# Encoder block: three attention branches, gated merge, SwiGLU feed-forward layer

A Trainium2 kernel in Tile, and a series of changes to it. Each change is traced through the code, then its result is given.

The kernel computes one encoder layer for 256 tokens of width 2048, with fp32 operands split into a float32r high part and a remainder, so that nearly every product is three matmuls accumulated in a PSUM bank. `product` walks one block of 512 columns at a time, while `pair` treats two blocks together and replaces some of their products by a seven-product scheme whose order stands in the `STEPS_` strings. `run` issues loads and splits a few steps ahead of the matmuls and calls `tick()` after each product list; `tick()` lets at most one waiting side job do its next step, such as a normalisation, a transpose or a softmax. Weight buffers cycle through the list `free`, and most activations live in tiles of the `big`, `mid` and `small` pools. Tile orders instructions by the accesses it sees in the order of the code, and inside `run` `InOrder` also keeps program order on the tensor and sync engines and chains the followed vector and scalar instructions.

## The inputs

The reference program's inputs, by name, type and shape:

~~~text
x: float32 [1, 256, 2048]
mem: float32 [1, 256, 2048]
rel_bias: float32 [32, 6]
g_mix: float32 [1, 2048]
w_in: float32 [1, 2048, 10240]
g_qa: float32 [1, 128]
g_ka: float32 [1, 128]
g_qb: float32 [1, 128]
g_kb: float32 [1, 128]
g_mem: float32 [1, 2048]
w_mem_kv: float32 [1, 2048, 1024]
g_qc: float32 [1, 128]
g_kc: float32 [1, 128]
w_br_a: float32 [1, 256, 2048]
w_br_b: float32 [1, 768, 2048]
w_br_c: float32 [1, 512, 2048]
w_o: float32 [1, 2048, 2048]
g_ffn: float32 [1, 2048]
w_ffn_in: float32 [1, 2048, 11264]
w_ffn_out: float32 [1, 5632, 2048]
~~~

## The kernel

This version passes the check below.

~~~python
import math
from contextlib import ExitStack
import numpy as np
import concourse.bass as bass
import concourse.tile as tile
from concourse import mybir
from concourse.masks import make_identity
from concourse._compat import with_exitstack
F32 = mybir.dt.float32
F32R = mybir.dt.float32r
I32 = mybir.dt.int32
AF = mybir.ActivationFunctionType
ALU = mybir.AluOpType
AX = mybir.AxisListType
P = 128
S = 256
T = S // P
D = 2048
KT = D // P
HD = 128
DFF = 5632
NC = 512
KF = DFF // P
PK = 2
AHEAD = 4
HEAD_GAINS = ("qa", "ka", "qb", "kb", "qc", "kc")
HEAD_LAG, SM_LAG, EVAC_LAG, PV_LAG = 5, 6, 3, 2
EPS = 1e-6
SCALE = 1.0 / math.sqrt(HD)
NEG = -1e30
A_HEADS, B_HEADS, B_KV, C_HEADS = 6, 6, 2, 4
DILS = ((64, 1), (64, 4), (64, 16))
BUCKETS, MAX_DIST = 32, 1024
GRID_W, THETA = 64, 10000.0
RELS = 2 * S - 1
_OFF = {"qa": 0, "ka": 6, "va": 12, "qb": 18, "kb": 24, "vb": 26, "qc": 28}
SLOTS = [(s[:2], int(s[2])) for s in """
    qc0 qc1 qc2 qc3  kb0 qb0 qb1 qb2  kb1 qb3 qb4 vb0  qb5 vb1 va0 va2
    ka0 ka2 ka4 qa0  qa2 qa4 ka1 ka3  ka5 qa1 qa3 qa5  va4 va1 va3 va5""".split()]
MEM_SLOTS = [("kc", _i) for _i in range(4)] + [("vc", _i) for _i in range(4)]
STEPS_GATE = [
    ("l0 l1 X0 X1 r0 W0 r1 W1 d4 P0 P1 d5 Y0 Y1 Q0 Q1 Z0 Z1 d6", "D4 H0 D5 H1 D6 D7", "d7"),
    ("l0 l1 X0 . . X1 r0 W0 r1 W1 P0 P1 . Y0 Q0 Q1 Y1", "Z0 Z1 D4 H0 D5 H1 D6 D7", "d4 d5 d6 d7"),
    ("l0 l1 X0 X1 . r0 W0 r1 W1 P0 P1 . Y0 Y1 . Q0 Q1 .", "Z0 Z1 D4 H0 D5 H1 D6 D7", "d4 d5 d6 d7")]
STEPS_O = ("l0 X0 . r0 W0 . P0 Y0 . Q0 .", "Z0 D2 H0 D3 d2 D6 d3 D7 D4 D5", "d6 d7 d4 d5")
STEPS_O2 = ("l0 X0 . r0 W0 . P0 Y0 . Q0 .", "Z0 D2 H0 D3 d2 D4 D5 d3 D6 D7", "d4 d5 d6 d7")
STEPS_FFN0 = ("l0 l1 X0 X1 . r0 W0 . r1 W1 . P0 P1 . Y0 Q0 Q1 Y1", "Z0 Z1 D6 H0 D7 H1 D4 D5", "d6 d7 d4 d5")
STEPS_FFN = ("l0 l1 X0 X1 . r0 W0 r1 W1 P0 P1 . Y0 Y1 . Q0 Q1 .", "Z0 Z1 D4 H0 D5 H1 D6 D7", "d4 d5 d6 d7")
STEPS_LAST = ("l0 l1 X0 X1 . r0 W0 . r1 W1 . P0 P1 . Y0 Q0 Q1 Y1", "Z0 Z1 H0 H1 D4 D5", "d4 d5")
STEPS_LAST2 = ("l0 l1 X0 X1 . r0 W0 r1 W1 P0 P1 . Y0 Q0 Q1 Y1", "Z0 Z1 D4 H0 D5 H1 d4 d5", "")
class InOrder:
    class _Engine:
        def __init__(self, owner, engine):
            self.owner, self.engine = owner, engine
        def __getattr__(self, name):
            op = getattr(self.engine, name)
            def issue(*args, **kw):
                ins = op(*args, **kw)
                if self.owner.on:
                    self.owner.tc.keep_in_program_order(ins)
                return ins
            return issue
    def __init__(self, tc):
        self.tc, self.on, self.before = tc, False, {}
        for name in ("tensor", "sync"):
            setattr(self, name, self._Engine(self, getattr(tc.nc, name)))
        for name in ("vector", "scalar", "gpsimd"):
            setattr(self, name, getattr(tc.nc, name))
    def follow(self, ins):
        if self.on:
            last = self.before.get(ins.ins.engine)
            if last is not None:
                self.tc.add_manual_dep(ins.ins, last, mybir.DependencyInfo(mybir.DependencyClass.NoSync,
                                                                           mybir.DependencyReason.DATA),
                                       reason="follow")
            self.before[ins.ins.engine] = ins.ins.name
@with_exitstack
def encoder_block(ctx: ExitStack, tc: tile.TileContext, a: dict, out: bass.AP):
    nc = InOrder(tc)
    const = ctx.enter_context(tc.tile_pool(name="const", bufs=1))
    small = ctx.enter_context(tc.tile_pool(name="small", bufs=4))
    wp = ctx.enter_context(tc.tile_pool(name="wp", bufs=4))
    rp = ctx.enter_context(tc.tile_pool(name="rp", bufs=6, side="right"))
    big = ctx.enter_context(tc.tile_pool(name="big", bufs=11, side="right"))
    mid = ctx.enter_context(tc.tile_pool(name="mid", bufs=5, side="right"))
    dram = ctx.enter_context(tc.tile_pool(name="dram", bufs=1, space=bass.MemoryType.DRAM))
    heads = ExitStack()
    early = heads.enter_context(tc.tile_pool(name="early", bufs=1))
    small.tile([P, 16], F32, name="fill", bufs=1)
    psum = ctx.enter_context(tc.tile_pool(name="psum", bufs=4, space=bass.MemoryType.PSUM))
    def s8(shape, name, dt=F32R, pool=None):
        return (pool or big).tile(shape, dt, name=name, tag="s8")
    def s4(shape, name, dt=F32):
        return mid.tile(shape, dt, name=name, tag="s4")
    def bank(name, tag="at"):
        return psum.tile([P, NC], F32, name=name, tag=tag, bufs=2 if tag in ("c1", "tp") else 4)
    def split(hi, lo, src, scale=None):
        if scale is None:
            nc.scalar.activation(hi, src, AF.Copy)
            nc.vector.tensor_sub(lo, src, hi.bitcast(F32))
        else:
            nc.scalar.activation(hi, src, AF.Copy, scale=scale)
            nc.vector.scalar_tensor_tensor(lo, src, scale, hi.bitcast(F32), op0=ALU.mult, op1=ALU.subtract)
    def root_of(v, shape, to):
        y = small.tile(shape, F32, name="rs_y")
        h = small.tile(shape, I32, name="rs_h")
        nc.follow(nc.vector.tensor_scalar(h, v.bitcast(I32), 1, None, op0=ALU.logical_shift_right))
        nc.follow(nc.vector.tensor_scalar(y.bitcast(I32), h, -1.0, float(0x5F3759DF), op0=ALU.mult, op1=ALU.add))
        for _ in range(3):
            yield 1
            t = small.tile(shape, F32, name="rs_t")
            y2 = small.tile(shape, F32, name="rs_y")
            nc.follow(nc.vector.scalar_tensor_tensor(t, y, -0.5, y, op0=ALU.mult, op1=ALU.mult))
            nc.follow(nc.vector.tensor_mul(t, t, v))
            nc.follow(nc.vector.scalar_tensor_tensor(y2, t, 1.5, y, op0=ALU.add, op1=ALU.mult))
            y = y2
        to.append(y)
    def rsqrt(v, shape):
        y = []
        for _ in root_of(v, shape, y):
            pass
        return y[0]
    def row_scale(ss, r):
        v = small.tile([P, T], F32, name="rs_v")
        nc.follow(nc.vector.tensor_scalar(v, ss, 1.0 / D, EPS, op0=ALU.mult, op1=ALU.add))
        y = []
        yield from root_of(v, [P, T], y)
        nc.follow(nc.vector.tensor_copy(r[:, 0], y[0]))
        nc.follow(nc.vector.tensor_mul(r[:, 1], y[0], y[0]))
    side, now = [], [0]
    def advance(job):
        try:
            lag = next(job[1])
            job[0] = now[0] + (lag or 1)
            return lag is not None
        except StopIteration:
            side.remove(job)
            return True
    def start(steps):
        job = [0, steps]
        side.append(job)
        advance(job)
    def tick():
        now[0] += 1
        for job in list(side):
            if job[0] <= now[0] and advance(job):
                break
    def urgent(steps):
        while True:
            with tc.high_priority():
                try:
                    lag = next(steps)
                except StopIteration:
                    return
            yield lag
    def finish():
        while side:
            tick()
    spare = []
    free, place_of = [(rp, f"raw{i}") for i in range(7)], {}
    def release(raw):
        free.append(place_of.pop(id(raw))[1])
    def load(src, k0, nk, parts=1):
        place = free.pop(0)
        raw = place[0].tile([P, PK, NC], F32, name=place[1], bufs=1)
        place_of[id(raw)] = raw, place
        c = k0 % PK * NC
        for k in range(0, nk, nk // parts):
            n = nk // parts
            nc.sync.dma_start(out=raw[:, k:k + n].rearrange("p k n -> p (k n)"),
                              in_=src[k0 // PK][:, c + k * NC:c + (k + n) * NC])
        return raw
    made = [0]
    def product(src, lhs, nk, head=(), beside={}):
        made[0] += 1
        ps = [bank("mm", ("tp", "c1")[made[0] % 2]) for _ in range(T)]
        k0 = 0
        while k0 < nk:
            n = head[0] if head else min(PK, nk - k0)
            head = head[1:]
            if k0 in beside:
                start(beside[k0])
            lhs(k0)
            raw = load(src, k0, n)
            hi = wp.tile([P, PK, NC], F32R, name="whi", bufs=4)
            lo = wp.tile([P, PK, NC], F32R, name="wlo", bufs=4)
            split(hi[:, :n], lo[:, :n], raw[:, :n])
            release(raw)
            for i in range(n):
                k = k0 + i
                xh, xl = lhs(k)
                for t in range(T):
                    c = slice(t * P, (t + 1) * P)
                    nc.tensor.matmul(ps[t], lhsT=xh[:, c], rhs=hi[:, i], start=(k == 0), stop=False)
                    nc.tensor.matmul(ps[t], lhsT=xh[:, c], rhs=lo[:, i], start=False, stop=False)
                    nc.tensor.matmul(ps[t], lhsT=xl[:, c], rhs=hi[:, i], start=False, stop=(k == nk - 1))
                tick()
            k0 += n
        return ps
    def load_T(src, g, tag):
        tiles = [s8([P, 4, 2, S], tag) for _ in range(KT // 4)]
        raws, have = {}, set()
        def get(k, fetch=False):
            k0 = k // 2 * 2
            tl = tiles[k // 4]
            if k0 not in raws:
                raws[k0] = early.tile([P, 2, S], F32, name="rawT", bufs=4)
                nc.sync.dma_start(out=raws[k0], in_=src[k0 // 2].rearrange("p (k s) -> p k s", s=S))
            if not fetch and k0 not in have:
                have.add(k0)
                for i in range(k0, k0 + 2):
                    split(tl[:, i % 4, 0], tl[:, i % 4, 1], raws[k0][:, i - k0], g[:, i:i + 1])
            return tl[:, k % 4, 0], tl[:, k % 4, 1]
        get.tiles = tiles
        return get
    known = set()
    def row_sums(src, r, pace, name):
        ss = small.tile([P, T, 2], F32, name="rss", bufs=1)
        for t in range(T):
            for h in range(2):
                rows = s4([P, D // 2], "rows")
                nc.sync.dma_start(out=rows, in_=src[t * P:(t + 1) * P, h * (D // 2):(h + 1) * (D // 2)])
                yield pace
                nc.scalar.activation(rows, rows, AF.Square, accum_out=ss[:, t, h:h + 1])
        sr = small.tile([P, T], F32, name="ss", bufs=1)
        nc.vector.tensor_reduce(sr, ss, axis=AX.X, op=ALU.add)
        for _ in row_scale(sr, r):
            pass
        known.add(name)
    def transposed(src, dst, g=None, lag=1, also=None):
        full = None
        for h in range(2):
            if h:
                yield lag
            tp = bank("tp", "tp")
            for k in range(2):
                for t in range(T):
                    nc.tensor.transpose(tp[:, k * S + t * P:k * S + (t + 1) * P],
                                        src[t][:, (2 * h + k) * P:(2 * h + k + 1) * P], ident)
            if g is None:
                d = dst(2 * h, 2)
                split(d[0], d[1], tp.rearrange("p (k s) -> p k s", s=S))
            else:
                for k in range(2):
                    d = dst(2 * h + k, 1)
                    split(d[0], d[1], tp[:, k * S:(k + 1) * S], g(2 * h + k))
            if also is not None:
                if full is None:
                    full = s4([P, 2, 4, P], "ffull")
                to, of = full[:, :, 2 * h:2 * h + 2], tp.rearrange("p (k t s) -> p k t s", t=T, s=P)
                if g is None:
                    nc.scalar.activation(to, of, AF.Copy)
                else:
                    for k in range(2):
                        nc.scalar.activation(to[:, k], of[:, k], AF.Copy, scale=g(2 * h + k))
        if also is not None:
            token_sums(full, also)
    def token_sums(full, to):
        raw = s4([P, 2, 4, P], "fraw")
        nc.vector.tensor_sub(raw[:, :, :2], full[:, :, :2], full[:, :, 1::2])
        nc.vector.tensor_sub(raw[:, :, 2], raw[:, :, 1], full[:, :, 0])
        nc.vector.tensor_add(raw[:, :, 3], raw[:, :, 2], full[:, :, 2])
        split(to[:, :, 0], to[:, :, 1], raw)
    gT = const.tile([P, 3, KT], F32, name="gT")
    nc.scalar.dma_start(out=gT, in_=a["g_rows"])
    ident = const.tile([P, P], F32, name="ident")
    make_identity(tc.nc, ident)
    idle = bank("idle", "tp")
    for _ in range(11):
        nc.tensor.matmul(idle[:, :P], lhsT=ident, rhs=ident, start=True, stop=True)
    two = const.tile([P, 2], F32, name="two")
    nc.vector.memset(two[:, :1], 1.0)
    nc.scalar.activation(two[:, 1:], two[:, :1], AF.Copy)
    gh = early.tile([P, 6, HD], F32, name="gh")
    rope = early.tile([P, 2, T, HD // 2], F32, name="rope")
    turns = early.tile([P, 2, 2, T, HD], F32, name="turns")
    relb = const.tile([P, A_HEADS], F32, name="relb")
    def constants():
        v = a["g_heads"]
        nc.sync.dma_start(out=gh, in_=bass.AP(tensor=v.tensor, offset=v.offset, ap=[[0, P], [HD, 6], [1, HD]]))
        yield 1
        nc.sync.dma_start(out=rope, in_=a["rope"])
        nc.vector.memset(relb[:64], NEG)
        nc.sync.dma_start(out=relb[:BUCKETS], in_=a["rel_bias"])
        yield 4
        for i, name in enumerate(("qb", "kb")):
            g = gh[:, HEAD_GAINS.index(name)].rearrange("p (d c) -> p d c", c=2)
            for c in range(2):
                to = [turns[:, i, w].rearrange("p t (d c) -> p t d c", c=2)[:, :, :, c] for w in range(2)]
                of = [g[:, :, k].unsqueeze(1).broadcast_to([P, T, HD // 2]) for k in (c, 1 - c)]
                nc.vector.tensor_mul(to[0], rope[:, 0], of[0])
                nc.vector.scalar_tensor_tensor(to[1], rope[:, 1], 2.0 * c - 1.0, of[1], op0=ALU.mult, op1=ALU.mult)
    def hold(n, steps):
        yield n
        yield from steps
    def fetch(get, pace):
        for k in range(0, KT, 2):
            get(k)
            yield pace
    bias = []
    def biases():
        tiles = [s8([P, 3, T, S], f"bias{i}", F32) for i in range(2)]
        bias.extend(tiles)
        yield 4
        for g in range(3):
            oneh, ones = s4([P, NC], "oneh"), s4([P, NC], "ones", F32R)
            nc.sync.dma_start(out=oneh[:64], in_=a["onehot"][:, g])
            yield 3
            nc.scalar.activation(ones[:64], oneh[:64], AF.Copy)
            rep = small.tile([P, P], F32, name="rep", bufs=1)
            reps = small.tile([P, 2, P], F32R, name="reps", bufs=1)
            for i in range(2):
                nc.vector.tensor_copy(rep[:64, 64 * i:64 * i + 64],
                                      relb[:64, 2 * g + i:2 * g + i + 1].to_broadcast([64, 64]))
            ps = bank("bias_ps")
            split(reps[:64, 0], reps[:64, 1], rep[:64])
            for i in range(2):
                nc.tensor.matmul(ps, lhsT=reps[:64, i], rhs=ones[:64], start=(i == 0), stop=(i == 1))
            row = s4([P, RELS], "row")
            nc.scalar.activation(row, ps[:, :RELS], AF.Copy)
            flat = dram.tile([P, RELS], F32, name=f"flat{g}")
            nc.sync.dma_start(out=flat, in_=row)
            yield 2
            for i in range(2):
                for h in range(2):
                    nc.sync.dma_start(out=tiles[i][64 * h:64 * h + 64, g],
                                      in_=bass.AP(tensor=flat.tensor,
                                                  offset=flat.offset + 64 * i * RELS + S - 1 - P * (T - 1) - 64 * h,
                                                  ap=[[RELS - 1, 64], [P, T], [1, S]]))
            yield 1
    count, more = [0], []
    def halves(*srcs):
        count[0] += 1
        pool, n = (more[0], 1) if more and count[0] % 5 == 0 else (wp, 4)
        hi = pool.tile([P, PK, NC], F32R, name="whi", bufs=n)
        lo = pool.tile([P, PK, NC], F32R, name="wlo", bufs=n)
        n = 0
        for v in srcs:
            v = v.unsqueeze(1) if len(v.shape) == 2 else v
            o = slice(n, n + v.shape[1])
            nc.follow(nc.scalar.activation(hi[:, o], v, AF.Copy))
            due.append((lo[:, o], v, hi[:, o].bitcast(F32)))
            n += v.shape[1]
        return hi, lo
    due, last_kind = [], [""]
    def low(n):
        while len(due) > n:
            nc.follow(nc.vector.tensor_sub(*due.pop(0)))
    def pair(src, lhs, lists, done, doubles=(), forms=None, operand=None, fresh="", early=False):
        lists = [l.split() for l in lists]
        order = sum(lists, [])
        nd, wholes = len(doubles), {c: sum(o[0] == c for o in order) for c in "dD"}
        left = {"Y": 2 * nd + 2 * wholes["d"], "X": 6 * nd, "V": 2 * nd + 2 * wholes["d"],
                "W": 4 * nd + 2 * wholes["D"], "Q": 2 * wholes["D"]}
        if not early:
            left["X"] += left.pop("V")
        ends = "YV" if early else "YX", "WQ"
        stops = {"X": [left["X"] - n * nd for n in (2, 4, 6)], "W": [left["W"] - 2 * nd]}
        ps, raws, seen, ended = {}, {}, {}, set()
        tags = "at", "c1" if more else "tp"
        def new(b):
            ps[b] = bank("mm" + b, tags[b in "WQ"])
            return ps[b]
        def mul(b, st, hi, lo):
            first = b not in ps
            to = new(b) if first else ps[b]
            left[b] -= 1
            stop = left[b] == 0 or nd > 0 and left[b] in stops.get(b, ())
            for i, (x, w) in enumerate(((st[0], hi), (st[0], lo), (st[1], hi))):
                nc.tensor.matmul(to, lhsT=x, rhs=w, start=first and i == 0, stop=stop and i == 2,
                                 skip_group_check=nd > 0)
        def at(k, t):
            h, l = lhs(k)
            return h[:, t * P:(t + 1) * P], l[:, t * P:(t + 1) * P]
        def ending():
            for c, (a, b) in enumerate(ends):
                if left[a] == left[b] == 0 and c not in ended:
                    ended.add(c)
                    with tc.high_priority():
                        done(c, [ps[a], ps[b]])
        def whole(u, c):
            def ready():
                last_kind[0] = ""
                if operand and c == 0:
                    operand(2 * u, True)
                parts = 2 if operand and u + c == 0 else 1
                raw = load((src(u, c),), 0, PK, parts)
                if operand and c == 0:
                    operand(2 * u)
                elif operand and 2 * u + 2 < KT:
                    operand(2 * u + 2, True)
                hi, lo = halves(*(raw[:, k] for k in range(PK)) if parts == 2 else (raw,))
                release(raw)
                def products():
                    for t in range(T):
                        for k in range(2):
                            mul(ends[c][t], at(2 * u + k, t), hi[:, k], lo[:, k])
                    ending()
                return products
            return ready
        def begin(m):
            j = doubles[m][0]
            t1 = load((src(j, 1),), 0, PK)
            raws[m] = {"b11": load((src(j, 0),), 0, PK), "t": t1}
            nc.gpsimd.dma_start(out=t1.rearrange("p k n -> p (k n)"), in_=src(j, 0), accum_op=ALU.add)
        def begin2(m):
            j = doubles[m][1]
            raws[m].update({"b22": load((src(j, 1),), 0, PK), "b21": load((src(j, 0),), 0, PK)})
        def wake(b, hi):
            if b in fresh:
                nc.tensor.matmul(ps[b], lhsT=hi[:, 0, :P], rhs=hi[:, 0], start=True, stop=True)
        def phase_end(kind, hi):
            seen[kind] = seen.get(kind, 0) + 1
            if seen[kind] < nd:
                return
            with tc.high_priority():
                if early and kind == "Q":
                    u = s4([P, NC], "u")
                    nc.follow(nc.scalar.activation(u, ps["X"], AF.Copy))
                    nc.follow(nc.vector.tensor_add(ps["V"], ps["V"], u))
                elif kind == "X":
                    new("Y")
                    wake("Y", hi)
                    nc.follow(nc.scalar.activation(ps["Y"], ps["X"], AF.Copy))
                elif kind == "W":
                    raws["m5"] = s4([P, NC], "m5")
                    nc.follow(nc.scalar.activation(raws["m5"], ps["W"], AF.Copy))
                elif kind == "P":
                    nc.follow(nc.vector.tensor_sub(ps["W"], raws["m5"], ps["X"]))
                if kind == "Q":
                    new("Q")
                    wake("Q", hi)
                    nc.follow(nc.vector.tensor_sub(ps["Q"], raws["m5"], ps["X"]))
        def seventh(kind, m):
            of = {"X": "b11", "W": "t", "Y": "b21", "P": "t", "Z": "b22", "Q": "b11", "H": "b21"}[kind]
            bk = {"P": "X", "Q": "X", "H": ends[0][1], "Z": "W"}.get(kind, kind)
            needs = {"Y": "X", "P": "X", "Z": "P", "Q": "P", "H": "Q"}
            def ready():
                r = raws[m]
                raw = r[of]
                if kind in "PQH" and last_kind[0] == {"P": "W", "Q": "X", "H": "Y"}[kind] + str(m):
                    low(0)
                last_kind[0] = kind + str(m)
                if kind == "P":
                    nc.follow(nc.vector.tensor_add(raw, raw, r["b22"]))
                elif kind == "Q":
                    nc.follow(nc.vector.tensor_sub(raw, r["t"], raw))
                elif kind == "H":
                    nc.follow(nc.vector.tensor_add(raw, r["t"], raw))
                hi, lo = halves(raw)
                for n in {"Q": ["b11"], "Z": ["b22"], "H": ["t", "b21"]}.get(kind, ()):
                    release(r.pop(n))
                def products():
                    assert kind not in needs or seen.get(needs[kind], 0) == nd, (kind, seen)
                    assert kind != "Z" or seen["W"] == nd
                    for i in range(2):
                        j, jj = (2 * v + i for v in doubles[m])
                        st = {"X": lambda: at(j, 0), "Y": lambda: at(jj, 0), "H": lambda: at(jj, 1),
                              "W": lambda: forms(m, i, 0), "P": lambda: forms(m, i, 1),
                              "Z": lambda: forms(m, i, 2), "Q": lambda: forms(m, i, 3)}[kind]()
                        mul(bk, st, hi[:, i], lo[:, i])
                    phase_end(kind, hi)
                    ending()
                return products
            return ready
        def step(o):
            if o == ".":
                return None
            kind, n = o[0], int(o[1:])
            if kind in "dD":
                return whole(n, "dD".index(kind))
            if kind in "lr":
                return lambda: (begin if kind == "l" else begin2)(n)
            return seventh(kind, n)
        return [[step(o) for o in l] for l in lists]
    def run(pairs, ahead):
        nc.on = True
        def steps():
            tail = []
            for front, back, end in pairs:
                for s in front:
                    if s is not None:
                        yield s
                    elif tail:
                        yield tail.pop(0)
                yield from tail
                yield from back
                tail = end
            yield from tail
        waiting = []
        for ready in steps():
            products = ready()
            if products is None:
                continue
            low(1)
            waiting.append(products)
            if len(waiting) > ahead:
                waiting.pop(0)()
                tick()
        low(0)
        for products in waiting:
            products()
            tick()
        nc.on = False
    whole_k = lambda n: ("", " ".join(d + str(u) for u in range(n) for d in "dD"), "")
    block_pair = lambda w, n: lambda u, c: w[n + c][u]
    headT, V = {}, {}
    s2 = heads.enter_context(tc.tile_pool(name="s2", bufs=16))
    def take_slots(ps, slots, r, name="x"):
        n = sum(s[0][0] != "v" for s in slots)
        if n:
            y = s4([P, T, 4, HD], "y")
            sq = s4([P, T, 4, HD], "sq")
            ss = small.tile([P, T, 4], F32, name="hss")
            with tc.high_priority():
                for t in range(T):
                    src = ps[t][:, :n * HD].rearrange("p (n d) -> p n d", d=HD)
                    nc.scalar.activation(sq[:, t, :n], src, AF.Square)
                    nc.scalar.activation(y[:, t, :n], src, AF.Copy)
                nc.vector.tensor_reduce(ss[:, :, :n], sq[:, :, :n], axis=AX.X, op=ALU.add)
        if name not in known:
            yield EVAC_LAG
        while name not in known:
            yield None
        with tc.high_priority():
            for i in range(n, len(slots)):
                v = s2.tile([P, 2, T, HD], F32R, name="V", tag="s2")
                V[slots[i]] = v
                for t in range(T):
                    split(v[:, 0, t], v[:, 1, t], ps[t][:, i * HD:(i + 1) * HD], r[:, 0, t:t + 1])
        if n:
            yield EVAC_LAG
            v = small.tile([P, T, 4], F32, name="hv")
            f = small.tile([P, T, 4], F32, name="hf")
            each = lambda w: r[:, w].unsqueeze(2).broadcast_to([P, T, n])
            nc.vector.tensor_mul(ss[:, :, :n], ss[:, :, :n], each(1))
            nc.vector.tensor_scalar(v[:, :, :n], ss[:, :, :n], 1.0 / HD, EPS, op0=ALU.mult, op1=ALU.add)
            nc.vector.tensor_mul(f[:, :, :n], rsqrt(v[:, :, :n], [P, T, n]), each(0))
            yield EVAC_LAG
            for t in range(T):
                for j in range(n):
                    nc.scalar.activation(y[:, t, j], y[:, t, j], AF.Copy, scale=f[:, t, j:j + 1])
            turned = slots[0][0][1] == "b"
            rot = s4([P, T, 4, HD], "rot") if turned else None
            j = 0
            while j < n:
                m = 1
                while j + m < n and slots[j + m][0] == slots[j][0]:
                    m += 1
                if turned:
                    tab = turns[:, ("qb", "kb").index(slots[j][0])]
                    for t in range(T):
                        cs, sn = (tab[:, w, t].unsqueeze(1).broadcast_to([P, m, HD]) for w in range(2))
                        yt, other = y[:, t, j:j + m], sq[:, t, j:j + m]
                        nc.vector.tensor_mul(rot[:, t, j:j + m], yt, cs)
                        pairs = lambda v: v.rearrange("p n (d c) -> p n d c", c=2)
                        for c in range(2):
                            nc.vector.tensor_mul(pairs(other)[:, :, :, c], pairs(yt)[:, :, :, 1 - c],
                                                 pairs(sn)[:, :, :, c])
                        nc.vector.tensor_add(rot[:, t, j:j + m], rot[:, t, j:j + m], other)
                else:
                    g = gh[:, HEAD_GAINS.index(slots[j][0])]
                    nc.gpsimd.tensor_mul(y[:, :, j:j + m], y[:, :, j:j + m],
                                         g.unsqueeze(1).unsqueeze(1).broadcast_to([P, T, m, HD]))
                j += m
            y = rot if turned else y
        if n:
            yield HEAD_LAG
            for j in range(n):
                tp = bank("hT")
                for t in range(T):
                    nc.tensor.transpose(tp[:, t * P:(t + 1) * P], y[:, t, j], ident)
                hT = s2.tile([P, 2, S], F32R, name="headT", tag="s2")
                with tc.high_priority():
                    split(hT[:, 0], hT[:, 1], tp[:, :S])
                headT[slots[j]] = hT
                if j % 2 and j < n - 1:
                    yield 1
        yield 2
        run_jobs()
    def attend(qs, ks, vs, bias, kt):
        g = len(qs)
        pr = s8([P, T, 3, S], "pr", F32)
        mx = small.tile([P, T], F32, name="mx")
        row = [T - 1 - t if bias is not None else t for t in range(T)]
        for i in range(g):
            sc = bank("sc")
            q, k = headT[qs[i]], headT[ks[i]]
            for t in range(T):
                c = slice(t * P, (t + 1) * P)
                o = sc[:, row[t] * S:(row[t] + 1) * S]
                nc.tensor.matmul(o, lhsT=q[:, 0, c], rhs=k[:, 0], start=True, stop=False)
                nc.tensor.matmul(o, lhsT=q[:, 0, c], rhs=k[:, 1], start=False, stop=False)
                nc.tensor.matmul(o, lhsT=q[:, 1, c], rhs=k[:, 0], start=False, stop=True)
            scv = sc.rearrange("p (t s) -> p t s", s=S)
            if bias is not None:
                nc.vector.scalar_tensor_tensor(pr[:, :, i, :], scv, SCALE, bias[:, i], op0=ALU.mult, op1=ALU.add)
                yield 1
        srcs, scale = (scv, SCALE) if bias is None else (pr.rearrange("p t g s -> p t (g s)"), 1.0)
        nc.vector.tensor_reduce(mx, srcs, axis=AX.X, op=ALU.max)
        nm = small.tile([P, T], F32, name="nm")
        nc.vector.tensor_scalar(nm, mx, -scale, None, op0=ALU.mult)
        den = small.tile([P, T], F32, name="den")
        dst = pr[:, :, :g, :].rearrange("p t g s -> p t (g s)")
        for t in range(T):
            nc.scalar.activation(dst[:, t], srcs[:, t], AF.Exp, bias=nm[:, t:t + 1], scale=scale,
                                 accum_out=den[:, t:t + 1])
        inv = small.tile([P, T], F32, name="inv")
        nc.vector.reciprocal(inv, den)
        for t in range(T):
            nc.vector.tensor_scalar(dst[:, t], dst[:, t], inv[:, t:t + 1], None, op0=ALU.mult)
        yield SM_LAG
        while not all(v in V for v in vs):
            yield None
        pTs = []
        def turn(i):
            tp = bank("pT")
            for k in range(T):
                for t in range(T):
                    nc.tensor.transpose(tp[:, k * S + t * P:k * S + (t + 1) * P],
                                        pr[:, row[t], i, k * P:(k + 1) * P], ident)
            pT = s4([P, 2, T, S], "pT", F32R)
            with tc.high_priority():
                split(pT[:, 0], pT[:, 1], tp.rearrange("p (k s) -> p k s", s=S))
            pTs.append(pT)
        turn(0)
        ops = bank("o")
        for i in range(g):
            yield PV_LAG
            if i + 1 < g:
                turn(i + 1)
            v, pT = V[vs[i]], pTs[i]
            for k in range(T):
                nc.tensor.matmul(ops[:, :S], lhsT=v[:, 0, k], rhs=pT[:, 0, k], start=(i + k == 0), stop=False)
                nc.tensor.matmul(ops[:, :S], lhsT=v[:, 0, k], rhs=pT[:, 1, k], start=False, stop=False)
                nc.tensor.matmul(ops[:, :S], lhsT=v[:, 1, k], rhs=pT[:, 0, k], start=False,
                                 stop=(i == g - 1 and k == T - 1))
        o = oT[kt // 4]
        split(o[:, kt % 4, 0], o[:, kt % 4, 1], ops[:, :S])
    jobs = [([("qc", h)], [("kc", h)], [("vc", h)], 2 + h) for h in range(C_HEADS)]
    jobs += [([("qb", h)], [("kb", h // 3)], [("vb", h // 3)], 6 + h) for h in range(B_HEADS)]
    jobs += [(*[[(n, i + 2 * g) for g in range(3)] for n in ("qa", "ka", "va")], i) for i in range(2)]
    def run_jobs():
        while jobs and all(s in headT for s in jobs[0][0] + jobs[0][1]):
            q, k, v, kt = jobs.pop(0)
            start(attend(q, k, v, bias[kt] if kt < 2 else None, kt))
    scales = const.tile([P, 3, 2, T], F32, name="scales")
    r_m, r_x, r_f = (scales[:, i] for i in range(3))
    memT = load_T(a["memT"], gT[:, 1], "memT")
    xT = load_T(a["xT"], gT[:, 0], "xT")
    def beginning():
        start(hold(6, row_sums(a["mem"], r_m, 3, "mem")))
        start(hold(10, constants()))
        start(hold(5, fetch(xT, 2)))
        yield pair(block_pair(a["w_mem"], 0), memT, whole_k(KT // 2),
                   lambda c, r: start(take_slots(r, MEM_SLOTS[4 * c:4 * c + 4], r_m, "mem")), operand=memT)
    run(beginning(), 3)
    oT = [s8([P, 4, 2, S], f"oT{i}") for i in range(3)]
    ol = lambda k: (oT[k // 4][:, k % 4, 0], oT[k // 4][:, k % 4, 1])
    for c in range(8):
        sums = {} if c else {0: row_sums(a["x"], r_x, 4, "x")}
        start(take_slots(product(a["w_qkv"][c], xT, KT, beside=sums), SLOTS[4 * c:4 * c + 4], r_x))
        if c == 0:
            start(biases())
    mg = [s8([P, D], f"mg{t}", F32) for t in range(T)]
    form_room = lambda n: [s8([P, 2, 2, 4, P], "forms") for _ in range(n)]
    gforms = []
    def gate_forms():
        yield 4
        gforms.extend(form_room(2))
        for g in range(2):
            full = s4([P, 2, 4, P], "ffull")
            hi, lo = (xT.tiles[g][:, :, i].rearrange("p (h i) s -> p h i s", i=2).bitcast(F32) for i in range(2))
            nc.vector.tensor_add(full.rearrange("p i (h t) s -> p h i (t s)", t=T), hi, lo)
            yield 2
            token_sums(full, gforms[g])
            yield 4
    for j in range(2):
        if j:
            start(gate_forms())
        n0 = j * NC
        gp = product(a["w_gate"][j], xT, KT)
        sg = s4([P, T, NC], "sg")
        for t in range(T):
            nc.scalar.activation(sg[:, t], gp[t], AF.Sigmoid, scale=r_x[:, 0, t:t + 1])
        bp = product(a["w_br"][j][:1], ol, 2)
        for t in range(T):
            nc.vector.tensor_mul(mg[t][:, n0:n0 + NC], bp[t], sg[:, t])
    finish()
    heads.close()
    more.append(ctx.enter_context(tc.tile_pool(name="more", bufs=1)))
    spare.append(ctx.enter_context(tc.tile_pool(name="spare", bufs=1)))
    free.extend((spare[0], f"more{i}") for i in range(2))
    class Part:
        def __init__(self, tl):
            self.tl = tl
        def tile(self, *args, **kw):
            return self.tl
    tail = ctx.enter_context(tc.tile_pool(name="tail", bufs=4))
    both = s8([P, 2, PK, NC], "both", F32, tail)
    free.extend((Part(both[:, i]), f"both{i}") for i in range(2))
    home = lambda n: big if n == 3 else tail
    mT, x1T, x, room = {}, [], [], []
    ss1 = const.tile([P, T, 4], F32, name="ss1")
    by_room = lambda tiles: lambda m, i, f: (tiles()[m][:, i, 0, (f + 1) % 4], tiles()[m][:, i, 1, (f + 1) % 4])
    TWO = (0, 1), (2, 3)
    def merging():
        nth = 0
        for b, (g0, k0, k1) in enumerate(((0, 0, 2), (8, 2, 6), (4, 6, 12))):
            for j in (0, 2) if b else (2,):
                sg, br = {}, {}
                def gates(c, r, j=j, b=b, sg=sg, br=br):
                    sg[c] = s4([P, T, NC], "sg")
                    for t in range(T):
                        nc.scalar.activation(sg[c][:, t], r[t], AF.Sigmoid, scale=r_x[:, 0, t:t + 1])
                    if c in br:
                        merge(c, [br[c][:, t] for t in range(T)], j, b, sg)
                def branch(c, r, j=j, b=b, sg=sg, br=br):
                    if c in sg:
                        return merge(c, r, j, b, sg)
                    br[c] = s4([P, T, NC], "br")
                    for t in range(T):
                        nc.scalar.activation(br[c][:, t], r[t], AF.Copy)
                def merge(c, r, j, b, sg):
                    n0 = (j + c) * NC
                    for t in range(T):
                        nc.vector.tensor_mul(sg[c][:, t] if b else mg[t][:, n0:n0 + NC], r[t], sg[c][:, t])
                    def later():
                        yield 1
                        for t in range(T):
                            m = mg[t][:, n0:n0 + NC]
                            nc.vector.tensor_add(m, m, sg[c][:, t])
                        if b == 2:
                            to = mT[j + c] = s8([P, 2, 4, S], "mT", pool=home(j + c))
                            if j + c == 0:
                                room.extend(form_room(1))
                            yield 4
                            yield from transposed([mg[t][:, n0:n0 + NC] for t in range(T)],
                                                  lambda k, n: (to[:, 0, k:k + n], to[:, 1, k:k + n]),
                                                  lag=2, also=room[0] if j + c == 0 else None)
                    if b:
                        start(urgent(later()))
                front, back, end = pair(block_pair(a["w_gate"], g0 + j), xT, STEPS_GATE[min(nth, 2)], gates, TWO,
                                        by_room(lambda: gforms), early=nth == 0, fresh="Y" if nth < 2 else "")
                n = (k1 - k0) // 2
                of_br = pair(lambda u, c, j=j, k0=k0: a["w_br"][j + c][k0 // PK + u], lambda k, k0=k0: ol(k0 + k),
                             ("", " ".join(o + str(u) for o in ("dD" if nth else "Dd") for u in range(n)), ""), branch)[1]
                yield (front, back + of_br, end) if nth else (front, back, end + of_br)
                nth += 1
    x1l = lambda k: (x1T[k // 4][:, 0, k % 4], x1T[k // 4][:, 1, k % 4])
    def projecting():
        def rows():
            yield 16
            for t in range(T):
                x.append(s8([P, D], f"x{t}", F32))
                nc.sync.dma_start(out=x[t], in_=a["x"][t * P:(t + 1) * P, :])
                yield 1
        start(rows())
        mTl = lambda k: (mT[k // 4][:, 0, k % 4], mT[k // 4][:, 1, k % 4])
        ended = []
        def root():
            yield 4
            ssr = small.tile([P, T], F32, name="ss", bufs=1)
            nc.follow(nc.vector.tensor_reduce(ssr, ss1, axis=AX.X, op=ALU.add))
            yield from row_scale(ssr, r_f)
        for n in (0, 2):
            def add(c, r, n=n):
                xc = [x[t][:, (n + c) * NC:(n + c + 1) * NC] for t in range(T)]
                for t in range(T):
                    nc.vector.tensor_add(xc[t], r[t], xc[t])
                ended.append(n + c)
                last = len(ended) == 4
                def later():
                    yield 1
                    sq = s4([P, T, NC], "sq")
                    for t in range(T):
                        nc.scalar.activation(sq[:, t], xc[t], AF.Square, accum_out=ss1[:, t, n + c:n + c + 1])
                    if last:
                        nc.scalar.activation(two[:, 1:], two[:, :1], AF.Silu)
                        start(urgent(root()))
                    yield 2
                    if not x1T:
                        x1T.extend(s8([P, 2, 4, S], "x1T") for _ in range(4))
                        room.extend(form_room(3))
                    yield from transposed(xc, lambda k, m: (x1T[n + c][:, 0, k], x1T[n + c][:, 1, k]),
                                          lambda k: gT[:, 2, 4 * (n + c) + k:4 * (n + c) + k + 1], 2,
                                          also=room[2 + n + c] if n == 0 else None)
                start(urgent(later()))
            yield pair(block_pair(a["w_o"], n), mTl, STEPS_O2 if n else STEPS_O, add, TWO[:1], by_room(lambda: room))
    def store(t, o):
        nc.sync.dma_start(out=out[t * P:(t + 1) * P, o], in_=x[t][:, o])
        yield 1
    def feeding():
        for c0, c1 in ((0, 4), (4, 8), (8, KF // 4)):
            hT = {}
            last = c1 == KF // 4
            hTl = lambda k, hT=hT: (hT[k // 4][:, 0, k % 4], hT[k // 4][:, 1, k % 4])
            for n in range(c0, c1):
                av = []
                def hidden(c, v, av=av, n=n - c0, hT=hT):
                    if c == 1:
                        av.append(s4([P, T, NC], "av"))
                        for t in range(T):
                            nc.scalar.activation(av[0][:, t], v[t], AF.Silu, scale=r_f[:, 0, t:t + 1])
                        return
                    for t in range(T):
                        nc.vector.tensor_mul(av[0][:, t], av[0][:, t], v[t])
                    def later():
                        tl = hT[n] = s8([P, 2, 4, S], "hT", pool=home(n))
                        yield 3
                        yield from transposed([av[0][:, t] for t in range(T)],
                                              lambda k, m: (tl[:, 0, k:k + m], tl[:, 1, k:k + m]), lag=2,
                                              also=room[n] if n < 2 else None)
                    start(urgent(later()))
                yield pair(lambda u, c, n=n: a["w_ffn"][n][2 * u + 1 - c], x1l, STEPS_FFN if n else STEPS_FFN0, hidden,
                           TWO, by_room(lambda: room[2:]))
            pairs = (STEPS_LAST, STEPS_LAST2) if last else (STEPS_FFN, STEPS_FFN)
            for n in (0, 2):
                def output(c, r, n=n, last=last):
                    final = last and n == 2 and c == 0
                    w = NC // 2 if final else NC
                    for t in range(T):
                        for h in range(NC // w):
                            o = slice((n + c) * NC + h * w, (n + c) * NC + (h + 1) * w)
                            nc.vector.scalar_tensor_tensor(x[t][:, o], r[t][:, h * w:(h + 1) * w],
                                                           r_f[:, 0, t:t + 1], x[t][:, o],
                                                           op0=ALU.mult, op1=ALU.add)
                            if last:
                                start(hold(1 if n else 4, store(t, o)))
                yield pair(lambda u, c, n=n, c0=c0: a["w_ffn_out"][n + c][2 * c0 + u], hTl, pairs[n // 2], output,
                           TWO, by_room(lambda: room))
    def everything():
        for stage in (merging, projecting, feeding):
            yield from stage()
    run(everything(), 4)
    finish()
def _bucket(rel):
    nb = BUCKETS // 2
    n = abs(rel)
    me = nb // 2
    if n < me:
        b = n
    else:
        b = min(nb - 1, me + int(math.log(n / me) / math.log(MAX_DIST / me) * (nb - me)))
    return b + (nb if rel > 0 else 0)
def _onehot():
    m = np.zeros((64, 3, NC), np.float32)
    for g, (radius, dil) in enumerate(DILS):
        for i in range(RELS):
            rel = i - (S - 1)
            ok = rel % dil == 0 and abs(rel // dil) <= radius
            m[_bucket(rel) if ok else BUCKETS, g, i] = 1.0
    return m
def _rope():
    rows = S // GRID_W
    r = np.repeat(np.arange(rows), GRID_W).astype(np.float32)
    c = np.tile(np.arange(GRID_W), rows).astype(np.float32)
    nf = HD // 4
    inv = (np.float64(THETA) ** (-np.arange(nf, dtype=np.float32) / np.float32(nf)).astype(np.float64)).astype(np.float32)
    ang = np.concatenate([r[:, None] * inv, c[:, None] * inv], -1).astype(np.float64)
    t = np.stack([np.cos(ang), np.sin(ang)]).astype(np.float32)
    return t.reshape(2, T, P, HD // 2).transpose(2, 0, 1, 3)
def _blocks(w):
    k, n = w.shape
    return w.reshape(k // P // PK, PK, P, n // NC, NC).transpose(3, 0, 2, 1, 4).reshape(n // NC, -1, P, PK * NC)
def _pairs(v, w):
    return np.stack([v, w], 2).reshape(v.shape[0], -1, *v.shape[2:])
def _layout(i):
    w_in = i["w_in"][0]
    cols = np.concatenate([np.arange(P) + P * (_OFF[n] + j) for n, j in SLOTS])
    by_k = lambda v: v[0].reshape(KT, P).T
    toks = lambda v: v[0].T.reshape(KT // 2, 2, P, S).transpose(0, 2, 1, 3).reshape(KT // 2, P, 2 * S)
    f = i["w_ffn_in"][0]
    d = {
        "x": i["x"][0], "mem": i["mem"][0], "xT": toks(i["x"]), "memT": toks(i["mem"]),
        "g_rows": np.stack([by_k(i[n]) for n in ("g_mix", "g_mem", "g_ffn")], 1),
        "g_heads": np.concatenate([i["g_" + n] for n in HEAD_GAINS]),
        "rel_bias": i["rel_bias"],
        "w_qkv": _blocks(w_in[:, cols]), "w_gate": _blocks(w_in[:, 32 * P:]),
        "w_mem": _blocks(i["w_mem_kv"][0]),
        "w_br": _blocks(np.concatenate([i["w_br_a"][0], i["w_br_c"][0], i["w_br_b"][0]])),
        "w_o": _blocks(i["w_o"][0]),
        "w_ffn": _pairs(_blocks(f[:, :DFF]), _blocks(f[:, DFF:])),
        "w_ffn_out": _blocks(i["w_ffn_out"][0]),
        "onehot": _onehot(), "rope": _rope(),
    }
    return d
def kernel(**inputs):
    import concourse.bacc as _bacc
    from concourse.bass_utils import run_bass_kernel_spmd as _run
    inputs = {n: np.asarray(v) for n, v in inputs.items()}
    nc = _bacc.Bacc("TRN2", target_bir_lowering=False, num_devices=1, dynamic_dma_scratch_size=4096)
    arrays, aps = {}, {}
    for name, v in _layout(inputs).items():
        v = np.ascontiguousarray(v)
        arrays[f"in_{name}"] = v
        aps[name] = nc.dram_tensor(f"in_{name}", v.shape, mybir.dt.from_np(v.dtype), kind="ExternalInput").ap()
    out = nc.dram_tensor("out_0", (S, D), F32, kind="ExternalOutput").ap()
    with tile.TileContext(nc, schedule_with_timeline_sim=True) as tc:
        encoder_block(tc, aps, out)
    r = _run(nc, [arrays], core_ids=[0])
    return r.results[0]["out_0"].reshape(1, S, D)
~~~

## The check

Each version is built for the chip and then run in the instruction-level simulator with its race detector on. The run must end, and the outputs must be finite and agree with the reference within bounds. A version can fail by a data race (a PSUM bank conflict among them), a semaphore race, a deadlock, NaN or inf, wrong values, a read of memory that it has not written, or a refusal by the build. The simulator fills memory that was never written with NaN and refuses most reads of bytes that still belong to an earlier tile. Tile gives a tile its slot at its first write; tiles of one tag take their slots in the order in which the code first writes them, while other ready work may be reordered; a deadlock over slots is found when the kernel is built.

## Change 1, to the kernel above

~~~diff
--- before.py
+++ after.py
@@ -759,7 +759,7 @@
         mTl = lambda k: (mT[k // 4][:, 0, k % 4], mT[k // 4][:, 1, k % 4])
         ended = []
         def root():
-            yield 4
+            yield 6
             ssr = small.tile([P, T], F32, name="ss", bufs=1)
             nc.follow(nc.vector.tensor_reduce(ssr, ss1, axis=AX.X, op=ALU.add))
             yield from row_scale(ssr, r_f)
~~~

The change lengthens the first wait of `root()` in `projecting` from 4 ticks to 6, so the reduction of `ss1` and the `row_scale` that fills `r_f` are issued later in the code's order. Two things are to be checked: whether every write of `r_f` still precedes the first read of it in `hidden`, and whether all four columns of `ss1` are written before `tensor_reduce` reads them.

The last `add` is called in the products of `d7`, which the fourth dot of `STEPS_FFN0` receives; Y0 Q0 Q1 Y1 Z0 Z1 D6 H0 D7 H1 D4 D5 follow, each with one tick. Count d7's own tick as 1. In it `later` issues its squares and starts `root()`, which becomes due at tick 7. `later` uses ticks 3 and 5 for its transposes. `root()` then reduces at tick 7, after Z1, and `root_of` takes ticks 8, 9 and 10 for its three Newton steps; tick 10, after D7, also writes `r_f`.

`hidden` with `c == 1` is called when W and Q are complete, in D5's products, between ticks 12 and 13. The write stands before the read in the code, and Tile makes the Silu wait for it.

For `ss1`, the `n == 0` pair writes columns 1 and 0. Column 3 is squared in the tick of the second pair's D7, ten ticks before tick 1, and column 2 at tick 1. The `accum_out` writes of all four columns precede the `tensor_reduce` of tick 7, which is ordered behind them.

Verdict: it passes the check.

Result: the version passed the check.

## Change 2, on top of change 1

~~~diff
--- before.py
+++ after.py
@@ -39,8 +39,8 @@
     ka0 ka2 ka4 qa0  qa2 qa4 ka1 ka3  ka5 qa1 qa3 qa5  va4 va1 va3 va5""".split()]
 MEM_SLOTS = [("kc", _i) for _i in range(4)] + [("vc", _i) for _i in range(4)]
 STEPS_GATE = [
-    ("l0 l1 X0 X1 r0 W0 r1 W1 d4 P0 P1 d5 Y0 Y1 Q0 Q1 Z0 Z1 d6", "D4 H0 D5 H1 D6 D7", "d7"),
-    ("l0 l1 X0 . . X1 r0 W0 r1 W1 P0 P1 . Y0 Q0 Q1 Y1", "Z0 Z1 D4 H0 D5 H1 D6 D7", "d4 d5 d6 d7"),
+    ("l0 l1 X0 X1 r0 W0 r1 W1 d4 P0 P1 d5 Y0 Y1 Q0 Q1 Z0 Z1 d6", "H0 D4 H1 D5 D6 D7", "d7"),
+    ("l0 l1 X0 . . X1 r0 W0 r1 W1 P0 P1 . Y0 Q0 Q1 Y1", "Z0 Z1 H0 D4 H1 D5 D6 D7", "d4 d5 d6 d7"),
     ("l0 l1 X0 X1 . r0 W0 r1 W1 P0 P1 . Y0 Y1 . Q0 Q1 .", "Z0 Z1 D4 H0 D5 H1 D6 D7", "d4 d5 d6 d7")]
 STEPS_O = ("l0 X0 . r0 W0 . P0 Y0 . Q0 .", "Z0 D2 H0 D3 d2 D6 d3 D7 D4 D5", "d6 d7 d4 d5")
 STEPS_O2 = ("l0 X0 . r0 W0 . P0 Y0 . Q0 .", "Z0 D2 H0 D3 d2 D4 D5 d3 D6 D7", "d4 d5 d6 d7")
@@ -101,32 +101,25 @@
         else:
             nc.scalar.activation(hi, src, AF.Copy, scale=scale)
             nc.vector.scalar_tensor_tensor(lo, src, scale, hi.bitcast(F32), op0=ALU.mult, op1=ALU.subtract)
-    def root_of(v, shape, to):
+    def rsqrt(v, shape):
         y = small.tile(shape, F32, name="rs_y")
         h = small.tile(shape, I32, name="rs_h")
         nc.follow(nc.vector.tensor_scalar(h, v.bitcast(I32), 1, None, op0=ALU.logical_shift_right))
         nc.follow(nc.vector.tensor_scalar(y.bitcast(I32), h, -1.0, float(0x5F3759DF), op0=ALU.mult, op1=ALU.add))
         for _ in range(3):
-            yield 1
             t = small.tile(shape, F32, name="rs_t")
             y2 = small.tile(shape, F32, name="rs_y")
             nc.follow(nc.vector.scalar_tensor_tensor(t, y, -0.5, y, op0=ALU.mult, op1=ALU.mult))
             nc.follow(nc.vector.tensor_mul(t, t, v))
             nc.follow(nc.vector.scalar_tensor_tensor(y2, t, 1.5, y, op0=ALU.add, op1=ALU.mult))
             y = y2
-        to.append(y)
-    def rsqrt(v, shape):
-        y = []
-        for _ in root_of(v, shape, y):
-            pass
-        return y[0]
+        return y
     def row_scale(ss, r):
         v = small.tile([P, T], F32, name="rs_v")
         nc.follow(nc.vector.tensor_scalar(v, ss, 1.0 / D, EPS, op0=ALU.mult, op1=ALU.add))
-        y = []
-        yield from root_of(v, [P, T], y)
-        nc.follow(nc.vector.tensor_copy(r[:, 0], y[0]))
-        nc.follow(nc.vector.tensor_mul(r[:, 1], y[0], y[0]))
+        y = rsqrt(v, [P, T])
+        nc.follow(nc.vector.tensor_copy(r[:, 0], y))
+        nc.follow(nc.vector.tensor_mul(r[:, 1], y, y))
     side, now = [], [0]
     def advance(job):
         try:
@@ -224,8 +217,7 @@
                 nc.scalar.activation(rows, rows, AF.Square, accum_out=ss[:, t, h:h + 1])
         sr = small.tile([P, T], F32, name="ss", bufs=1)
         nc.vector.tensor_reduce(sr, ss, axis=AX.X, op=ALU.add)
-        for _ in row_scale(sr, r):
-            pass
+        row_scale(sr, r)
         known.add(name)
     def transposed(src, dst, g=None, lag=1, also=None):
         full = None
@@ -414,11 +406,7 @@
             if seen[kind] < nd:
                 return
             with tc.high_priority():
-                if early and kind == "Q":
-                    u = s4([P, NC], "u")
-                    nc.follow(nc.scalar.activation(u, ps["X"], AF.Copy))
-                    nc.follow(nc.vector.tensor_add(ps["V"], ps["V"], u))
-                elif kind == "X":
+                if kind == "X":
                     new("Y")
                     wake("Y", hi)
                     nc.follow(nc.scalar.activation(ps["Y"], ps["X"], AF.Copy))
@@ -427,13 +415,13 @@
                     nc.follow(nc.scalar.activation(raws["m5"], ps["W"], AF.Copy))
                 elif kind == "P":
                     nc.follow(nc.vector.tensor_sub(ps["W"], raws["m5"], ps["X"]))
-                if kind == "Q":
+                elif kind == "Q":
                     new("Q")
                     wake("Q", hi)
                     nc.follow(nc.vector.tensor_sub(ps["Q"], raws["m5"], ps["X"]))
         def seventh(kind, m):
             of = {"X": "b11", "W": "t", "Y": "b21", "P": "t", "Z": "b22", "Q": "b11", "H": "b21"}[kind]
-            bk = {"P": "X", "Q": "X", "H": ends[0][1], "Z": "W"}.get(kind, kind)
+            bk = {"P": "X", "Q": "X", "H": "X", "Z": "W"}.get(kind, kind)
             needs = {"Y": "X", "P": "X", "Z": "P", "Q": "P", "H": "Q"}
             def ready():
                 r = raws[m]
@@ -758,11 +746,6 @@
         start(rows())
         mTl = lambda k: (mT[k // 4][:, 0, k % 4], mT[k // 4][:, 1, k % 4])
         ended = []
-        def root():
-            yield 6
-            ssr = small.tile([P, T], F32, name="ss", bufs=1)
-            nc.follow(nc.vector.tensor_reduce(ssr, ss1, axis=AX.X, op=ALU.add))
-            yield from row_scale(ssr, r_f)
         for n in (0, 2):
             def add(c, r, n=n):
                 xc = [x[t][:, (n + c) * NC:(n + c + 1) * NC] for t in range(T)]
@@ -777,7 +760,10 @@
                         nc.scalar.activation(sq[:, t], xc[t], AF.Square, accum_out=ss1[:, t, n + c:n + c + 1])
                     if last:
                         nc.scalar.activation(two[:, 1:], two[:, :1], AF.Silu)
-                        start(urgent(root()))
+                        yield 1
+                        ssr = small.tile([P, T], F32, name="ss", bufs=1)
+                        nc.follow(nc.vector.tensor_reduce(ssr, ss1, axis=AX.X, op=ALU.add))
+                        row_scale(ssr, r_f)
                     yield 2
                     if not x1T:
                         x1T.extend(s8([P, 2, 4, S], "x1T") for _ in range(4))
~~~

The change folds the generator `root_of` into `rsqrt`, makes `row_scale` a plain call that `later` now makes for `r_f`, moves H steps ahead of D steps in two `STEPS_GATE` entries, sends H to bank X, and drops the `early` addition into V. Two things are to be checked: whether `r_f` is written before `hidden` reads it, and whether bank V in the `early` pair receives every product that `left["V"]` counts and its sum needs.

The last `later` issues its squares in the tick after `d7`, yields 1, and one tick on, after Y0, reduces `ss1` and runs `row_scale` straight through. `hidden` first reads `r_f` in D5's products, the twelfth list after d7. This place holds.

The `early` pair is `nth == 0`, with `b` 0 and `j` 2. Its `ends[0]` is "YV", `nd` is 2 and there are four d steps, so `left["V"]` starts at 2*2 + 2*4 = 12. The steps d4 to d7 take off 8. H0 and H1 now go to X, whose count falls from 0 to -4, and V stays at 4. `left[a] == left[b] == 0` never holds for `c == 0`, so `gates(0, ...)` is not called. `branch(0, ...)` then only fills `br[0]`, so `merge` does not fill `mg[t][:, 1024:1536]` at `b == 0`.

At `b == 1`, `j == 2`, `later` executes `nc.vector.tensor_add(m, m, sg[c][:, t])` on those columns, with `mg[0]` first. Its `s8` slot still holds an earlier tile's bytes there. The dropped sum of X into V is a second fault, but V is never handed on.

Verdict: it reads memory that it has not written, or goes out of bounds.

Result: the version read memory that it had not written, or went out of bounds.

~~~text
RuntimeError: Attempt to read data for sbuf tensor mg0_2848 (id: 542) accessed memory that's potentially conflicting with
  - bias0_785 (line 92, id: 151)
~~~

## Change 3, on top of change 1

~~~diff
--- before.py
+++ after.py
@@ -39,8 +39,8 @@
     ka0 ka2 ka4 qa0  qa2 qa4 ka1 ka3  ka5 qa1 qa3 qa5  va4 va1 va3 va5""".split()]
 MEM_SLOTS = [("kc", _i) for _i in range(4)] + [("vc", _i) for _i in range(4)]
 STEPS_GATE = [
-    ("l0 l1 X0 X1 r0 W0 r1 W1 d4 P0 P1 d5 Y0 Y1 Q0 Q1 Z0 Z1 d6", "D4 H0 D5 H1 D6 D7", "d7"),
-    ("l0 l1 X0 . . X1 r0 W0 r1 W1 P0 P1 . Y0 Q0 Q1 Y1", "Z0 Z1 D4 H0 D5 H1 D6 D7", "d4 d5 d6 d7"),
+    ("l0 l1 X0 X1 r0 W0 r1 W1 d4 P0 P1 d5 Y0 Y1 Q0 Q1 Z0 Z1 d6", "H0 D4 H1 D5 D6 D7", "d7"),
+    ("l0 l1 X0 . . X1 r0 W0 r1 W1 P0 P1 . Y0 Q0 Q1 Y1", "Z0 Z1 H0 D4 H1 D5 D6 D7", "d4 d5 d6 d7"),
     ("l0 l1 X0 X1 . r0 W0 r1 W1 P0 P1 . Y0 Y1 . Q0 Q1 .", "Z0 Z1 D4 H0 D5 H1 D6 D7", "d4 d5 d6 d7")]
 STEPS_O = ("l0 X0 . r0 W0 . P0 Y0 . Q0 .", "Z0 D2 H0 D3 d2 D6 d3 D7 D4 D5", "d6 d7 d4 d5")
 STEPS_O2 = ("l0 X0 . r0 W0 . P0 Y0 . Q0 .", "Z0 D2 H0 D3 d2 D4 D5 d3 D6 D7", "d4 d5 d6 d7")
@@ -101,32 +101,25 @@
         else:
             nc.scalar.activation(hi, src, AF.Copy, scale=scale)
             nc.vector.scalar_tensor_tensor(lo, src, scale, hi.bitcast(F32), op0=ALU.mult, op1=ALU.subtract)
-    def root_of(v, shape, to):
+    def rsqrt(v, shape):
         y = small.tile(shape, F32, name="rs_y")
         h = small.tile(shape, I32, name="rs_h")
         nc.follow(nc.vector.tensor_scalar(h, v.bitcast(I32), 1, None, op0=ALU.logical_shift_right))
         nc.follow(nc.vector.tensor_scalar(y.bitcast(I32), h, -1.0, float(0x5F3759DF), op0=ALU.mult, op1=ALU.add))
         for _ in range(3):
-            yield 1
             t = small.tile(shape, F32, name="rs_t")
             y2 = small.tile(shape, F32, name="rs_y")
             nc.follow(nc.vector.scalar_tensor_tensor(t, y, -0.5, y, op0=ALU.mult, op1=ALU.mult))
             nc.follow(nc.vector.tensor_mul(t, t, v))
             nc.follow(nc.vector.scalar_tensor_tensor(y2, t, 1.5, y, op0=ALU.add, op1=ALU.mult))
             y = y2
-        to.append(y)
-    def rsqrt(v, shape):
-        y = []
-        for _ in root_of(v, shape, y):
-            pass
-        return y[0]
+        return y
     def row_scale(ss, r):
         v = small.tile([P, T], F32, name="rs_v")
         nc.follow(nc.vector.tensor_scalar(v, ss, 1.0 / D, EPS, op0=ALU.mult, op1=ALU.add))
-        y = []
-        yield from root_of(v, [P, T], y)
-        nc.follow(nc.vector.tensor_copy(r[:, 0], y[0]))
-        nc.follow(nc.vector.tensor_mul(r[:, 1], y[0], y[0]))
+        y = rsqrt(v, [P, T])
+        nc.follow(nc.vector.tensor_copy(r[:, 0], y))
+        nc.follow(nc.vector.tensor_mul(r[:, 1], y, y))
     side, now = [], [0]
     def advance(job):
         try:
@@ -224,8 +217,7 @@
                 nc.scalar.activation(rows, rows, AF.Square, accum_out=ss[:, t, h:h + 1])
         sr = small.tile([P, T], F32, name="ss", bufs=1)
         nc.vector.tensor_reduce(sr, ss, axis=AX.X, op=ALU.add)
-        for _ in row_scale(sr, r):
-            pass
+        row_scale(sr, r)
         known.add(name)
     def transposed(src, dst, g=None, lag=1, also=None):
         full = None
@@ -758,11 +750,6 @@
         start(rows())
         mTl = lambda k: (mT[k // 4][:, 0, k % 4], mT[k // 4][:, 1, k % 4])
         ended = []
-        def root():
-            yield 6
-            ssr = small.tile([P, T], F32, name="ss", bufs=1)
-            nc.follow(nc.vector.tensor_reduce(ssr, ss1, axis=AX.X, op=ALU.add))
-            yield from row_scale(ssr, r_f)
         for n in (0, 2):
             def add(c, r, n=n):
                 xc = [x[t][:, (n + c) * NC:(n + c + 1) * NC] for t in range(T)]
@@ -777,7 +764,10 @@
                         nc.scalar.activation(sq[:, t], xc[t], AF.Square, accum_out=ss1[:, t, n + c:n + c + 1])
                     if last:
                         nc.scalar.activation(two[:, 1:], two[:, :1], AF.Silu)
-                        start(urgent(root()))
+                        yield 1
+                        ssr = small.tile([P, T], F32, name="ss", bufs=1)
+                        nc.follow(nc.vector.tensor_reduce(ssr, ss1, axis=AX.X, op=ALU.add))
+                        row_scale(ssr, r_f)
                     yield 2
                     if not x1T:
                         x1T.extend(s8([P, 2, 4, S], "x1T") for _ in range(4))
~~~

The change makes `rsqrt` and `row_scale` plain calls, computes `r_f` inside `later` instead of `root()`, and moves H steps ahead of D steps in two `STEPS_GATE` entries. Two things are to be checked: whether each moved H finds Q complete and its `t` and `b21` buffers free of pending `due` reads, and whether `ss1` is complete before the reduction and `r_f` written before `hidden` reads it.

The first entry's front ends `Q0 Q1 Z0 Z1 d6`; the second's ends `Q0 Q1 Y1`, and `Z0 Z1` open its back list. Products run in list order, so `seen["Q"]` is 2 before H0. In the `early` pair d4 has opened V and the end of Q has added `u` to it. `run` calls `low(1)` after each `ready()`, so only the newest entry can stay in `due`. For H0 it reads d6's own buffer in the first list and `b22` of Z1 in the second; for H1 it reads D4's own buffer. The entries of Y on `b21` and of P on `t` are already issued, so H's `tensor_add` overwrites nothing still to be read.

The last `later` squares column 2 in the tick after `d7`, counted here as tick 1; columns 0, 1 and 3 were squared by earlier `later` jobs. One tick on, after Y0, it reduces `ss1`, and `row_scale` runs through to `r_f`. `hidden` reads `r_f` in D5's products, twelve lists after d7. `x1T[2]` is filled at ticks 4 and 6, before D4 uses it.

Verdict: it passes the check.

Result: the version passed the check.

## Change 4, to the kernel above

~~~diff
--- before.py
+++ after.py
@@ -160,13 +160,15 @@
     free, place_of = [(rp, f"raw{i}") for i in range(7)], {}
     def release(raw):
         free.append(place_of.pop(id(raw))[1])
-    def load(src, k0, nk, parts=1):
+    def load(src, k0, nk, parts=1, between=None):
         place = free.pop(0)
         raw = place[0].tile([P, PK, NC], F32, name=place[1], bufs=1)
         place_of[id(raw)] = raw, place
         c = k0 % PK * NC
         for k in range(0, nk, nk // parts):
             n = nk // parts
+            if k and between:
+                between(k0 + k)
             nc.sync.dma_start(out=raw[:, k:k + n].rearrange("p k n -> p (k n)"),
                               in_=src[k0 // PK][:, c + k * NC:c + (k + n) * NC])
         return raw
@@ -199,17 +201,22 @@
         return ps
     def load_T(src, g, tag):
         tiles = [s8([P, 4, 2, S], tag) for _ in range(KT // 4)]
-        raws, have = {}, set()
-        def get(k, fetch=False):
+        raws, fetched, have = {}, set(), set()
+        def get(k, fetch=False, n=2):
             k0 = k // 2 * 2
             tl = tiles[k // 4]
+            ks = range(k0, k0 + 2) if n == 2 else (k,)
             if k0 not in raws:
                 raws[k0] = early.tile([P, 2, S], F32, name="rawT", bufs=4)
-                nc.sync.dma_start(out=raws[k0], in_=src[k0 // 2].rearrange("p (k s) -> p k s", s=S))
-            if not fetch and k0 not in have:
-                have.add(k0)
-                for i in range(k0, k0 + 2):
-                    split(tl[:, i % 4, 0], tl[:, i % 4, 1], raws[k0][:, i - k0], g[:, i:i + 1])
+            if not fetched.intersection(ks):
+                nc.sync.dma_start(out=raws[k0][:, ks[0] - k0:ks[0] - k0 + n],
+                                  in_=src[k0 // 2].rearrange("p (k s) -> p k s", s=S)[:, ks[0] - k0:ks[0] - k0 + n])
+            fetched.update(ks)
+            if not fetch:
+                for i in ks:
+                    if i not in have:
+                        have.add(i)
+                        split(tl[:, i % 4, 0], tl[:, i % 4, 1], raws[k0][:, i - k0], g[:, i:i + 1])
             return tl[:, k % 4, 0], tl[:, k % 4, 1]
         get.tiles = tiles
         return get
@@ -266,7 +273,7 @@
     ident = const.tile([P, P], F32, name="ident")
     make_identity(tc.nc, ident)
     idle = bank("idle", "tp")
-    for _ in range(11):
+    for _ in range(8):
         nc.tensor.matmul(idle[:, :P], lhsT=ident, rhs=ident, start=True, stop=True)
     two = const.tile([P, 2], F32, name="two")
     nc.vector.memset(two[:, :1], 1.0)
@@ -329,7 +336,7 @@
                                                   ap=[[RELS - 1, 64], [P, T], [1, S]]))
             yield 1
     count, more = [0], []
-    def halves(*srcs):
+    def halves(*srcs, each=None):
         count[0] += 1
         pool, n = (more[0], 1) if more and count[0] % 5 == 0 else (wp, 4)
         hi = pool.tile([P, PK, NC], F32R, name="whi", bufs=n)
@@ -338,6 +345,9 @@
         for v in srcs:
             v = v.unsqueeze(1) if len(v.shape) == 2 else v
             o = slice(n, n + v.shape[1])
+            if each:
+                low(0)
+                each(n)
             nc.follow(nc.scalar.activation(hi[:, o], v, AF.Copy))
             due.append((lo[:, o], v, hi[:, o].bitcast(F32)))
             n += v.shape[1]
@@ -361,12 +371,15 @@
         def new(b):
             ps[b] = bank("mm" + b, tags[b in "WQ"])
             return ps[b]
-        def mul(b, st, hi, lo):
+        def mul(b, st, hi, lo, lo_last=False):
             first = b not in ps
             to = new(b) if first else ps[b]
             left[b] -= 1
             stop = left[b] == 0 or nd > 0 and left[b] in stops.get(b, ())
-            for i, (x, w) in enumerate(((st[0], hi), (st[0], lo), (st[1], hi))):
+            terms = [(st[0], hi), (st[0], lo), (st[1], hi)]
+            if lo_last:
+                terms[1:] = terms[:0:-1]
+            for i, (x, w) in enumerate(terms):
                 nc.tensor.matmul(to, lhsT=x, rhs=w, start=first and i == 0, stop=stop and i == 2,
                                  skip_group_check=nd > 0)
         def at(k, t):
@@ -381,20 +394,23 @@
         def whole(u, c):
             def ready():
                 last_kind[0] = ""
+                parts = 2 if operand and u + c == 0 else 1
                 if operand and c == 0:
-                    operand(2 * u, True)
-                parts = 2 if operand and u + c == 0 else 1
-                raw = load((src(u, c),), 0, PK, parts)
-                if operand and c == 0:
+                    operand(2 * u, True, 3 - parts)
+                raw = load((src(u, c),), 0, PK, parts, lambda k: operand(k, True, 1))
+                if parts == 2:
+                    pass
+                elif operand and c == 0:
                     operand(2 * u)
                 elif operand and 2 * u + 2 < KT:
                     operand(2 * u + 2, True)
-                hi, lo = halves(*(raw[:, k] for k in range(PK)) if parts == 2 else (raw,))
+                hi, lo = halves(*(raw[:, k] for k in range(PK)) if parts == 2 else (raw,),
+                                each=(lambda k: operand(k, False, 1)) if parts == 2 else None)
                 release(raw)
                 def products():
-                    for t in range(T):
-                        for k in range(2):
-                            mul(ends[c][t], at(2 * u + k, t), hi[:, k], lo[:, k])
+                    for i in range(2 * T):
+                        t, k = (i % T, i // T) if parts == 2 else (i // 2, i % 2)
+                        mul(ends[c][t], at(2 * u + k, t), hi[:, k], lo[:, k], parts == 2)
                     ending()
                 return products
             return ready
@@ -776,7 +792,6 @@
                     for t in range(T):
                         nc.scalar.activation(sq[:, t], xc[t], AF.Square, accum_out=ss1[:, t, n + c:n + c + 1])
                     if last:
-                        nc.scalar.activation(two[:, 1:], two[:, :1], AF.Silu)
                         start(urgent(root()))
                     yield 2
                     if not x1T:
~~~

The change splits the first operand fetch and conversion into single-`k` parts, reorders the first block's products, and removes three idle matmuls and the early Silu activation. Two things are to be checked: whether `fetched` and `have` make `get` load and split `k` 0 and 1 once each before their products, and whether the reordered `mul` calls keep every term and the right `start` and `stop` per bank.

For `d0` the order is `operand(0, True, 1)`, the DMA of weight half 0, `between(1)`, which is `operand(1, True, 1)`, and the DMA of half 1. `fetched` grows from {0} to {0, 1}, so each column of `raws[0]` is loaded once. `halves` calls `each(0)` and `each(1)`, which enter 0 and 1 in `have` and split each once. The calls from `at` find both and only return the views. From `d1` on, `3 - parts` is 2 and a pair is handled whole.

With `T` = 2 the loop visits (t, k) = (0,0), (1,0), (0,1), (1,1), so banks Y and X each get both k. `terms[1:] = terms[:0:-1]` swaps the last two terms and keeps all three. `start` falls on each bank's first term, and `left` runs from 16 to 0, so `stop` falls in d7.

Eight `idle` matmuls remain, each with `start=True`. The removed Silu only rewrote `two[:, 1:]`; as the Trainium skill's page "ScalarE: Activation LUTs" states, the compiler back end places a table load before any activation needing one.

Verdict: it passes the check.

Result: the version passed the check.

## Change 5, to the kernel above

~~~diff
--- before.py
+++ after.py
@@ -112,6 +112,7 @@
             y2 = small.tile(shape, F32, name="rs_y")
             nc.follow(nc.vector.scalar_tensor_tensor(t, y, -0.5, y, op0=ALU.mult, op1=ALU.mult))
             nc.follow(nc.vector.tensor_mul(t, t, v))
+            yield 1
             nc.follow(nc.vector.scalar_tensor_tensor(y2, t, 1.5, y, op0=ALU.add, op1=ALU.mult))
             y = y2
         to.append(y)
~~~

The change adds a `yield 1` inside each of the three Newton steps of `root_of`, between `tensor_mul` and the final `scalar_tensor_tensor`, with the first wait in `root()` left at 4 ticks. Two things are to be checked: whether `r_f` is written in the code's order before `hidden` first reads it, and whether the `rs_t`, `rs_y` and `rs_v` tiles stay valid across the added yield.

The last `add` is called in the products of `d7`; count its tick as 1, with Y0 Q0 Q1 Y1 Z0 Z1 D6 H0 D7 H1 D4 D5 taking ticks 2 to 13. At tick 1 `later` starts `root()`, due at tick 5. `later` stands ahead of it in `side` and takes tick 5 for its second transpose, and `tick()` breaks after one advance. So `root()` reduces and seeds at tick 6. Three Newton steps of two advances fill ticks 7 to 12, and tick 12, after D4, writes `r_f`. `hidden` with `c == 1` is called in D5's products, after tick 12 and before tick 13. The Silu's read follows the write in the code, and Tile makes it wait.

`small` has 4 slots each for `rs_t`, `rs_y` and `rs_v`. This `root_of` writes three `rs_t` and four `rs_y` tiles, and `row_scale` one `rs_v`. `take_slots` and `row_sums`, which use the same names, were drained by `finish()` before `run(everything(), 4)`. So `t`, `y` and `v` are intact at each resumption. `rsqrt` and `row_sums` exhaust the generator in a `for` loop, where a yield costs no tick.

Verdict: it passes the check.

Result: the version passed the check.
